# Order of the weight prefetches and their waits on the sync queue, in the conv input projection and the q/k/v projection

A Trainium2 kernel in raw Bass, reviewed for correctness before it was run.

## The reference

~~~python
import jax, jax.numpy as jnp
from jax import lax
import numpy as np
D_MODEL = 1024
BATCH = 1
SEQ = 1024
DEPTH = 2
GRID_W = 64
CTX_LEN = 256
EXPAND = 2
D_INNER = EXPAND * D_MODEL
M_HEADS = 4
M_HEAD_DIM = D_INNER // M_HEADS
CHUNK = 64
N_CONV_LAYERS = (DEPTH + 1) // 2
N_MLSTM_LAYERS = DEPTH // 2
EPS = 1e-6
kernel_name = "hybrid_shortconv_mlstm_dit"
def _rmsnorm(x, g):
    xf = x.astype(jnp.float32)
    y = xf * lax.rsqrt(jnp.mean(xf * xf, axis=-1, keepdims=True) + EPS)
    return (y * g.astype(jnp.float32)).astype(x.dtype)
def _modulate(x, g, shift, scale):
    return _rmsnorm(x, g) * (1 + scale) + shift
def _dwconv3(u, w):
    pad = [(0, 0)] * (u.ndim - 2) + [(1, 1), (0, 0)]
    p = jnp.pad(u, pad)
    return p[..., :-2, :] * w[0] + p[..., 1:-1, :] * w[1] + p[..., 2:, :] * w[2]
def _grid_conv3(u, w):
    b, s, ch = u.shape
    rows = s // GRID_W
    return _dwconv3(u.reshape(b, rows, GRID_W, ch), w).reshape(b, s, ch)
def _shortconv_mixer(h, w_in, w_conv, w_out, conv_fn):
    b_gate, c_gate, u, z = jnp.split(h @ w_in, 4, axis=-1)
    y = b_gate * conv_fn(c_gate * u, w_conv)
    return (y * jax.nn.silu(z)) @ w_out
def _zero_state(b):
    return (jnp.zeros((b, M_HEADS, M_HEAD_DIM, M_HEAD_DIM), jnp.float32),
            jnp.zeros((b, M_HEADS, M_HEAD_DIM), jnp.float32),
            jnp.zeros((b, M_HEADS), jnp.float32))
def _mlstm_scan(q, k, v, ig, lf, state):
    b, nh, t, dh = q.shape
    nc = t // CHUNK
    def to_chunks(a):
        return jnp.moveaxis(a.reshape(b, nh, nc, CHUNK, *a.shape[3:]), 2, 0)
    mask = jnp.tril(jnp.ones((CHUNK, CHUNK), bool))
    def step(carry, xs):
        c_prev, n_prev, m_prev = carry
        qc, kc, vc, ic, fc = xs
        bcum = jnp.cumsum(fc, axis=-1)
        dmat = bcum[..., :, None] - bcum[..., None, :] + ic[..., None, :]
        dmat = jnp.where(mask, dmat, -jnp.inf)
        m_inter = bcum + m_prev[..., None]
        m_j = jnp.maximum(m_inter, dmat.max(-1))
        s = jnp.einsum('bhjd,bhsd->bhjs', qc, kc) * jnp.exp(dmat - m_j[..., None])
        w_inter = jnp.exp(m_inter - m_j)
        num = w_inter[..., None] * jnp.einsum('bhjd,bhde->bhje', qc, c_prev) + jnp.einsum('bhjs,bhse->bhje', s, vc)
        den = w_inter * jnp.einsum('bhjd,bhd->bhj', qc, n_prev) + s.sum(-1)
        h = num / jnp.maximum(jnp.abs(den), jnp.exp(-m_j))[..., None]
        b_last = bcum[..., -1]
        g = b_last[..., None] - bcum + ic
        m_new = jnp.maximum(b_last + m_prev, g.max(-1))
        w_decay = jnp.exp(b_last + m_prev - m_new)
        w_s = jnp.exp(g - m_new[..., None])
        c_new = w_decay[..., None, None] * c_prev + jnp.einsum('bhs,bhsd,bhse->bhde', w_s, kc, vc)
        n_new = w_decay[..., None] * n_prev + jnp.einsum('bhs,bhsd->bhd', w_s, kc)
        return (c_new, n_new, m_new), h
    state, hs = lax.scan(step, state, (to_chunks(q), to_chunks(k), to_chunks(v), to_chunks(ig), to_chunks(lf)))
    h = jnp.moveaxis(hs, 0, 2).reshape(b, nh, t, dh)
    return h, state
def _mlstm_final_state(k, v, ig, lf):
    bcum = jnp.cumsum(lf, axis=-1)
    b_last = bcum[..., -1]
    g = b_last[..., None] - bcum + ig
    m = jnp.maximum(b_last, g.max(-1))
    w = jnp.exp(g - m[..., None])
    return (jnp.einsum('bht,bhtd,bhte->bhde', w, k, v), jnp.einsum('bht,bhtd->bhd', w, k), m)
def _flip_t(a):
    return jnp.flip(a, axis=2)
def _mlstm_inputs(u, w_conv, wq, wk, wv, w_gate, b_gate, conv_fn):
    b, t, _ = u.shape
    u_c = jax.nn.silu(conv_fn(u, w_conv))
    uc_h = u_c.reshape(b, t, M_HEADS, M_HEAD_DIM)
    u_h = u.reshape(b, t, M_HEADS, M_HEAD_DIM)
    q = jnp.einsum('bthd,hde->bthe', uc_h, wq)
    k = jnp.einsum('bthd,hde->bthe', uc_h, wk) * (M_HEAD_DIM ** -0.5)
    v = jnp.einsum('bthd,hde->bthe', u_h, wv)
    gin = jnp.concatenate([q.reshape(b, t, D_INNER), k.reshape(b, t, D_INNER), v.reshape(b, t, D_INNER)], axis=-1)
    gates = (gin @ w_gate + b_gate).astype(jnp.float32).reshape(b, t, 4, M_HEADS)
    gates = jnp.transpose(gates, (2, 0, 3, 1))
    to_bhtd = lambda a: jnp.transpose(a, (0, 2, 1, 3)).astype(jnp.float32)
    return to_bhtd(q), to_bhtd(k), to_bhtd(v), gates, u_c
def _mlstm_mixer(h, w_in, w_conv, wq, wk, wv, w_gate, b_gate, norm_g, skip, w_out, conv_fn, st_f, st_b):
    b, t, _ = h.shape
    u, z, o_pre = jnp.split(h @ w_in, 3, axis=-1)
    q, k, v, g, u_c = _mlstm_inputs(u, w_conv, wq, wk, wv, w_gate, b_gate, conv_fn)
    h_f, st_f = _mlstm_scan(q, k, v, g[0], jax.nn.log_sigmoid(g[1]), st_f)
    h_b, st_b = _mlstm_scan(_flip_t(q), _flip_t(k), _flip_t(v), _flip_t(g[2]),
                            jax.nn.log_sigmoid(_flip_t(g[3])), st_b)
    h_sum = h_f + _flip_t(h_b)
    mu = jnp.mean(h_sum, axis=-1, keepdims=True)
    var = jnp.mean(jnp.square(h_sum - mu), axis=-1, keepdims=True)
    hn = (h_sum - mu) * lax.rsqrt(var + EPS)
    hn = jnp.transpose(hn, (0, 2, 1, 3)).reshape(b, t, D_INNER).astype(h.dtype) * norm_g
    y = jax.nn.sigmoid(o_pre) * hn
    y = (y + skip * u_c) * jax.nn.silu(z)
    return y @ w_out, st_f, st_b
def _mlstm_context_states(h, w_in, w_conv, wq, wk, wv, w_gate, b_gate):
    u = h @ w_in[:, :D_INNER]
    q, k, v, g, _ = _mlstm_inputs(u, w_conv, wq, wk, wv, w_gate, b_gate, _dwconv3)
    st_f = _mlstm_final_state(k, v, g[0], jax.nn.log_sigmoid(g[1]))
    st_b = _mlstm_final_state(_flip_t(k), _flip_t(v), _flip_t(g[2]), jax.nn.log_sigmoid(_flip_t(g[3])))
    return st_f, st_b
def setup_inputs(seed: int = 0) -> dict:
    key = jax.random.key(seed)
    ks = jax.random.split(key, 32)
    f32 = jnp.float32
    nrm = lambda k, shape, scale: jax.random.normal(k, shape, f32) * scale
    nc, nm, h = N_CONV_LAYERS, N_MLSTM_LAYERS, M_HEADS
    f_bias = jnp.linspace(3.0, 6.0, h, dtype=f32)
    b_gate = jnp.concatenate([nrm(ks[20], (nm, h), 0.1), f_bias + nrm(ks[21], (nm, h), 0.1),
                              nrm(ks[22], (nm, h), 0.1), f_bias + nrm(ks[23], (nm, h), 0.1)], axis=-1)
    return {
        "x": nrm(ks[0], (BATCH, SEQ, D_MODEL), 1.0),
        "c": nrm(ks[1], (BATCH, D_MODEL), 1.0),
        "ctx": nrm(ks[2], (BATCH, CTX_LEN, D_MODEL), 1.0),
        "c_ctx": nrm(ks[3], (D_MODEL,), 1.0),
        "norm_g": 1.0 + nrm(ks[4], (DEPTH, D_MODEL), 0.05),
        "mod_w": nrm(ks[5], (DEPTH, D_MODEL, 3 * D_MODEL), 0.5 * D_MODEL ** -0.5),
        "mod_b": nrm(ks[6], (DEPTH, 3 * D_MODEL), 0.02),
        "conv_w_in": nrm(ks[7], (nc, D_MODEL, 4 * D_INNER), D_MODEL ** -0.5),
        "conv_w": nrm(ks[8], (nc, 3, D_INNER), 3 ** -0.5),
        "conv_w_out": nrm(ks[9], (nc, D_INNER, D_MODEL), D_INNER ** -0.5),
        "m_w_in": nrm(ks[10], (nm, D_MODEL, 3 * D_INNER), D_MODEL ** -0.5),
        "m_conv_w": nrm(ks[11], (nm, 3, D_INNER), 3 ** -0.5),
        "m_wq": nrm(ks[12], (nm, h, M_HEAD_DIM, M_HEAD_DIM), M_HEAD_DIM ** -0.5),
        "m_wk": nrm(ks[13], (nm, h, M_HEAD_DIM, M_HEAD_DIM), M_HEAD_DIM ** -0.5),
        "m_wv": nrm(ks[14], (nm, h, M_HEAD_DIM, M_HEAD_DIM), M_HEAD_DIM ** -0.5),
        "m_w_gate": nrm(ks[15], (nm, 3 * D_INNER, 4 * h), 0.3 * (3 * D_INNER) ** -0.5),
        "m_b_gate": b_gate,
        "m_norm_g": 1.0 + nrm(ks[16], (nm, D_INNER), 0.05),
        "m_skip": 1.0 + nrm(ks[17], (nm, D_INNER), 0.1),
        "m_w_out": nrm(ks[18], (nm, D_INNER, D_MODEL), D_INNER ** -0.5),
        "final_g": 1.0 + nrm(ks[19], (D_MODEL,), 0.05),
    }
def reference(x, c, ctx, c_ctx, norm_g, mod_w, mod_b, conv_w_in, conv_w, conv_w_out,
              m_w_in, m_conv_w, m_wq, m_wk, m_wv, m_w_gate, m_b_gate, m_norm_g, m_skip, m_w_out, final_g):
    b = x.shape[0]
    sc = jax.nn.silu(c)
    scc = jax.nn.silu(c_ctx)
    for i in range(DEPTH):
        last = i == DEPTH - 1
        j = i // 2
        shift, scale, gate = jnp.split(sc @ mod_w[i] + mod_b[i], 3, axis=-1)
        hx = _modulate(x, norm_g[i], shift[:, None], scale[:, None])
        if i % 2 == 0:
            x = x + gate[:, None] * _shortconv_mixer(hx, conv_w_in[j], conv_w[j], conv_w_out[j], _grid_conv3)
            if not last:
                shift_c, scale_c, gate_c = jnp.split(scc @ mod_w[i] + mod_b[i], 3, axis=-1)
                hc = _modulate(ctx, norm_g[i], shift_c, scale_c)
                ctx = ctx + gate_c * _shortconv_mixer(hc, conv_w_in[j], conv_w[j], conv_w_out[j], _dwconv3)
        else:
            shift_c, scale_c, gate_c = jnp.split(scc @ mod_w[i] + mod_b[i], 3, axis=-1)
            hc = _modulate(ctx, norm_g[i], shift_c, scale_c)
            if last:
                st_f, st_b = _mlstm_context_states(hc, m_w_in[j], m_conv_w[j], m_wq[j], m_wk[j], m_wv[j],
                                                   m_w_gate[j], m_b_gate[j])
            else:
                yc, st_f, st_b = _mlstm_mixer(hc, m_w_in[j], m_conv_w[j], m_wq[j], m_wk[j], m_wv[j],
                                              m_w_gate[j], m_b_gate[j], m_norm_g[j], m_skip[j], m_w_out[j],
                                              _dwconv3, _zero_state(b), _zero_state(b))
                ctx = ctx + gate_c * yc
            yx, _, _ = _mlstm_mixer(hx, m_w_in[j], m_conv_w[j], m_wq[j], m_wk[j], m_wv[j],
                                    m_w_gate[j], m_b_gate[j], m_norm_g[j], m_skip[j], m_w_out[j],
                                    _grid_conv3, st_f, st_b)
            x = x + gate[:, None] * yx
    return _rmsnorm(x, final_g)
_drawn_inputs = setup_inputs
def setup_inputs(seed=0):
    import zlib
    import numpy as np
    out = dict(_drawn_inputs(seed))
    spreads = {}
    factors = {'ctx': 3.106, 'm_w_gate': 3.678, 'm_norm_g': 8.0, 'm_skip': 4.19}
    for name, (base, spread) in spreads.items():
        noise = np.random.default_rng([zlib.crc32(name.encode()), seed]).standard_normal(out[name].shape)
        drawn = base * np.exp(spread * noise) if base else spread * noise
        out[name] = __import__('jax').numpy.asarray(drawn.astype(out[name].dtype))
    for name, factor in factors.items():
        out[name] = (out[name] * factor).astype(out[name].dtype)
    return out
~~~

## The kernel before

This version passed the check below.

Parts that the change does not touch are left out, as marked.

~~~python
import concourse.bass as bass
from concourse import mybir
from contextlib import ExitStack
D = 1024
DI = 2048
TX = 1024
TC = 256
TT = TX + TC
HEADS = 4
DH = DI // HEADS
ROW = 64
EPS = 1e-6
P = 128
KD = D // P
KI = DI // P
KH = DH // P
NT = TT // P
NTX = TX // P
BANK = 512
GROUPS = [(0, 512), (512, 512), (1024, 256)]
F32 = mybir.dt.float32
F32R = mybir.dt.float32r
ALU = mybir.AluOpType
ACT = mybir.ActivationFunctionType
COL_CONV, COL_MCONV, COL_NORM, COL_SKIP, COL_G, COL_C = 0, 48, 96, 112, 128, 144
# ... lines 26 to 36 left out
def build(nc, io):
    es = ExitStack()
    with es:
        held = []
        def sem(name):
            held.append(nc.alloc_semaphore(name=name))
# ... lines 43 to 47 left out
        def dram(name, shape):
            return nc.dram_tensor(name, shape, F32, kind="Internal").ap()
        keep = {
            "ps": es.enter_context(nc.psum_tensor("ps", [P, 8, BANK], F32)),
            "ident": es.enter_context(nc.sbuf_tensor("ident", [P, P], F32)),
            "par": es.enter_context(nc.sbuf_tensor("par", [P, 160], F32)),
            "mod": es.enter_context(nc.sbuf_tensor("mod", [P, 2, 2, 2, KD], F32)),
# ... lines 55 to 68 left out
        for layer in range(2):
            with ExitStack() as hold:
                h_hi = hold.enter_context(nc.sbuf_tensor(f"h{layer}_hi", [P, KD, TT], F32R))
                h_lo = hold.enter_context(nc.sbuf_tensor(f"h{layer}_lo", [P, KD, TT], F32R))
# ... lines 73 to 79 left out
            if layer == 1:
                with ExitStack() as hold:
                    cols = hold.enter_context(nc.sbuf_tensor("a_cols", [P, NT, 2, HEADS], F32))
                    em = hold.enter_context(nc.sbuf_tensor("em_cols", [P, NTX, 2, HEADS], F32))
                    with ExitStack() as inner:
                        gates = inner.enter_context(nc.sbuf_tensor("gates", [P, TT], F32))
# ... lines 86 to 93 left out
def modulation(nc, sem, keep, scr, io):
    ps, ident, par, mod = keep["ps"], keep["ident"], keep["par"], keep["mod"]
    NCH = 3 * D // BANK
    RING = 3
    with ExitStack() as st:
        sb = lambda n, s, d=F32: st.enter_context(nc.sbuf_tensor(n, s, d))
# ... lines 100 to 176 left out
def norm_phase(nc, sem, keep, scr, io, layer, h_hi, h_lo):
    ps, ident, mod = keep["ps"], keep["ident"], keep["mod"]
    GT = [(0, 4), (4, 4), (8, 2)]
# ... lines 180 to 185 left out
    with ExitStack() as st:
        sb = lambda n, s, d=F32: st.enter_context(nc.sbuf_tensor(f"n{layer}_{n}", s, d))
        x, xn = sb("x", [P, 4, D]), sb("xn", [P, 2, 4, D])
        junk, ss, rt, rs = sb("junk", [P, D]), sb("ss", [P, NT]), sb("rt", [P, NT]), sb("rs", [P, NT])
        hf = sb("hf", [P, 2, BANK])
        s_x = [sem(f"n{layer}_x_loaded{i}") for i in range(4)]
        s_ss, s_ms, s_rt, s_rs, s_xn, s_tr, s_hf, s_hi, s_lo = (sem(f"n{layer}_{n}") for n in (
            "squared", "mean", "root", "rsqrt", "scaled", "turned", "modulated", "hi_made", "lo_made"))
        with nc.Block() as block:
            @block.sync
            def _(sp):
                for t in range(NT):
                    if t >= 4:
                        sp.wait_ge(s_xn, t - 3)
                    sp.dma_start(x[:, t % 4, :], src(t)).then_inc(s_x[t % 4], 16)
            def chunks():
                n = 0
                for g, (t0, nt) in enumerate(GT):
                    for k in range(KD):
                        yield n, g, t0, nt, k
                        n += 1
            @block.scalar
            def _(act):
                def roots(t):
                    act.wait_ge(s_x[t % 4], 16 * (t // 4 + 1))
                    if t:
                        act.wait_ge(s_ss, t)
                    nc.scalar.activation(junk[:, :], x[:, t % 4, :], ACT.Square, accum_out=ss[:, t:t + 1]).then_inc(s_ss, 1)
                    act.wait_ge(s_ms, t + 1)
                    nc.scalar.activation(rt[:, t:t + 1], rs[:, t:t + 1], ACT.Sqrt).then_inc(s_rt, 1)
                for t in range(4):
                    roots(t)
                for n, g, t0, nt, k in chunks():
                    if k < 4 and t0 + nt + k < min(NT, t0 + nt + 4):
                        roots(t0 + nt + k)
                    s = 0 if g < 2 else 1
                    act.wait_ge(s_tr, n + 1)
                    if n >= 2:
                        act.wait_ge(s_lo, n - 1)
                    nc.scalar.activation(hf[:, n % 2, 0:nt * P], ps[:, n % 4, 0:nt * P], ACT.Identity,
                                         bias=mod[:, layer, 1, s, k:k + 1], scale=mod[:, layer, 0, s, k:k + 1]).then_inc(s_hf, 1)
                    act.wait_ge(s_hf, n + 1)
                    nc.scalar.activation(h_hi[:, k, t0 * P:(t0 + nt) * P], hf[:, n % 2, 0:nt * P], ACT.Copy).then_inc(s_hi, 1)
            @block.vector
            def _(dve):
                def scale(t):
                    dve.wait_ge(s_ss, t + 1)
                    nc.vector.tensor_scalar(rs[:, t:t + 1], ss[:, t:t + 1], 1.0 / D, EPS, ALU.mult, ALU.add).then_inc(s_ms, 1)
                    dve.wait_ge(s_rt, t + 1)
                    nc.vector.reciprocal(ss[:, t:t + 1], rt[:, t:t + 1]).then_inc(s_rs, 1)
                    dve.wait_ge(s_rs, t + 1)
                    if t >= 8:
                        dve.wait_ge(s_tr, KD)
                    nc.vector.tensor_scalar(xn[:, (t // 4) % 2, t % 4, :], x[:, t % 4, :], ss[:, t:t + 1], None, ALU.mult).then_inc(s_xn, 1)
                for t in range(4):
                    scale(t)
                for n, g, t0, nt, k in chunks():
                    if k < 4 and t0 + nt + k < min(NT, t0 + nt + 4):
                        scale(t0 + nt + k)
                    dve.wait_ge(s_hi, n + 1)
                    cols = slice(t0 * P, (t0 + nt) * P)
                    nc.vector.tensor_tensor(h_lo[:, k, cols], hf[:, n % 2, 0:nt * P], h_hi[:, k, cols].bitcast(F32), ALU.subtract).then_inc(s_lo, 1)
            @block.tensor
            def _(pe):
                for n, g, t0, nt, k in chunks():
                    if k == 0:
                        pe.wait_ge(s_xn, t0 + nt)
                    if n >= 4:
                        pe.wait_ge(s_hf, n - 3)
                    for i in range(nt):
                        tr = nc.tensor.transpose(ps[:, n % 4, i * P:(i + 1) * P], xn[:, g % 2, i, k * P:(k + 1) * P], ident[:, :])
                    tr.then_inc(s_tr, 1)
def conv_taps(nc, dve, out, x, par, col0, f, s_done, base):
    tap = lambda j: par[:, bass.ds(col0 + j * KI + f, 1)]
    nc.vector.tensor_scalar(out[:, :], x[:, :], tap(1), None, ALU.mult).then_inc(s_done, 1)
    xr, orow = (a[:, 0:TX].rearrange("p (r c) -> p r c", c=ROW) for a in (x, out))
    dve.wait_ge(s_done, base + 1)
    nc.vector.scalar_tensor_tensor(orow[:, :, 1:], xr[:, :, :-1], tap(0), orow[:, :, 1:], ALU.mult, ALU.add).then_inc(s_done, 1)
    nc.vector.scalar_tensor_tensor(out[:, TX + 1:], x[:, TX:TT - 1], tap(0), out[:, TX + 1:], ALU.mult, ALU.add).then_inc(s_done, 1)
    dve.wait_ge(s_done, base + 3)
    nc.vector.scalar_tensor_tensor(orow[:, :, :-1], xr[:, :, 1:], tap(2), orow[:, :, :-1], ALU.mult, ALU.add).then_inc(s_done, 1)
    nc.vector.scalar_tensor_tensor(out[:, TX:TT - 1], x[:, TX + 1:], tap(2), out[:, TX:TT - 1], ALU.mult, ALU.add).then_inc(s_done, 1)
def conv_in_phase(nc, sem, keep, scr, io, h_hi, h_lo):
    ps, par = keep["ps"], keep["par"]
    UNITS = (1, 2, 3, 0)
    U, G = len(UNITS), len(GROUPS)
    CH = U * G
    R = 6
    w_src = io["conv_w_in"][0].rearrange("(k p) n -> p k n", p=P)
    y_dst = scr["yT"].rearrange("(f p) t -> f p t", p=P)
    with ExitStack() as st:
        sb = lambda n, s, d=F32: st.enter_context(nc.sbuf_tensor(f"a0_{n}", s, d))
        raw, w_hi, w_lo = sb("raw", [P, U, KD, P]), sb("w_hi", [P, U, KD, P], F32R), sb("w_lo", [P, U, KD, P], F32R)
        ev = sb("ev", [P, U, TT])
        sg, cu, cv, y = sb("sg", [P, TT]), sb("cu", [P, TT]), sb("cv", [P, TT]), sb("y", [P, TT])
        s_w = [sem(f"a0_w_loaded{q}") for q in range(U)]
        s_hi, s_lo, s_mm, s_ev, s_sg, s_ew, s_y, s_st = (sem(f"a0_{n}") for n in (
            "w_hi_made", "w_lo_made", "chunk_done", "chunk_read", "sigmoid", "mixed", "y_made", "y_stored"))
        EW = 8
        with nc.Block() as block:
            @block.sync
            def _(sp):
                def load(f, q):
                    sp.dma_start(raw[:, q], w_src[:, :, bass.ds(UNITS[q] * DI + f * P, P)]).then_inc(s_w[q], 16)
                def store(f):
                    sp.wait_ge(s_y, f + 1)
                    sp.dma_start(y_dst[bass.ds(f, 1)].rearrange("a p t -> p (a t)"), y[:, :]).then_inc(s_st, 16)
                for q in range(U):
                    load(0, q)
                def step(f, first, last):
                    nxt = f + 1 if first or last else sp.snap(f + 1)
                    if not last:
                        for q in range(U):
                            sp.wait_ge(s_lo, U * f + q + 1)
                            load(nxt, q)
                    if not first:
                        store(f - 1)
                over(sp, KI, step)
                store(KI - 1)
                sp.wait_ge(s_st, 16 * KI)
            @block.tensor
            def _(pe):
                def step(f, first, last):
                    for q in range(U):
                        pe.wait_ge(s_lo, U * f + q + 1)
                        for g, (t0, n) in enumerate(GROUPS):
                            c = q * G + g
                            if not (first and c < R):
                                pe.wait_ge(s_ev, CH * f + c - R + 1)
                            out = ps[:, c % R, 0:n]
                            for k in range(KD):
                                mm = mm3(nc, out, w_hi[:, q, k], w_lo[:, q, k], h_hi[:, k, t0:t0 + n], h_lo[:, k, t0:t0 + n], k == 0, k == KD - 1)
                            mm.then_inc(s_mm, 1)
                over(pe, KI, step, last_differs=False)
            @block.scalar
            def _(act):
                def split(f, q):
                    act.wait_ge(s_w[q], 16 * (f + 1))
                    nc.scalar.activation(w_hi[:, q], raw[:, q], ACT.Copy).then_inc(s_hi, 1)
                for q in range(U):
                    split(0, q)
                def step(f, first, last):
                    for q in range(U):
                        if not first:
                            act.wait_ge(s_ew, EW * (f - 1) + (6, 6, 7, 8)[q])
                        for g, (t0, n) in enumerate(GROUPS):
                            c = q * G + g
                            act.wait_ge(s_mm, CH * f + c + 1)
                            if q == 2:
                                nc.scalar.activation(sg[:, t0:t0 + n], ps[:, c % R, 0:n], ACT.Sigmoid).then_inc(s_sg, 1)
                            nc.scalar.activation(ev[:, q, t0:t0 + n], ps[:, c % R, 0:n], ACT.Copy).then_inc(s_ev, 1)
                        if not last:
                            split(f + 1, q)
                over(act, KI, step)
            @block.vector
            def _(dve):
                def split(f, q, mm=None):
                    dve.wait_ge(s_hi, U * f + q + 1)
                    nc.vector.tensor_tensor(w_lo[:, q], raw[:, q], w_hi[:, q].bitcast(F32), ALU.subtract).then_inc(s_lo, 1)
                for q in range(U):
                    split(0, q)
                def step(f, first, last):
                    if not last:
                        split(f + 1, 0)
                    dve.wait_ge(s_ev, CH * f + 2 * G)
                    nc.vector.tensor_tensor(cu[:, :], ev[:, 0, :], ev[:, 1, :], ALU.mult).then_inc(s_ew, 1)
                    dve.wait_ge(s_ew, EW * f + 1)
                    conv_taps(nc, dve, cv, cu, par, COL_CONV, f, s_ew, EW * f + 1)
                    if not last:
                        split(f + 1, 1)
                    dve.wait_ge(s_ev, CH * f + 3 * G)
                    dve.wait_ge(s_sg, G * (f + 1))
                    dve.wait_ge(s_ew, EW * f + 6)
                    nc.vector.tensor_tensor(ev[:, 2, :], ev[:, 2, :], sg[:, :], ALU.mult).then_inc(s_ew, 1)
                    dve.wait_ge(s_ew, EW * f + 7)
                    nc.vector.tensor_tensor(cv[:, :], cv[:, :], ev[:, 2, :], ALU.mult).then_inc(s_ew, 1)
                    if not last:
                        split(f + 1, 2)
                    dve.wait_ge(s_ev, CH * (f + 1))
                    dve.wait_ge(s_ew, EW * f + 8)
                    if not first:
                        dve.wait_ge(s_st, 16 * f)
                    nc.vector.tensor_tensor(y[:, :], cv[:, :], ev[:, 3, :], ALU.mult).then_inc(s_y, 1)
                    if not last:
                        split(f + 1, 3)
                over(dve, KI, step)
def lstm_in_phase(nc, sem, keep, scr, io, h_hi, h_lo):
    ps, par = keep["ps"], keep["par"]
    U = 3
    GR = (GROUPS, GROUPS[:2], GROUPS[:2])
    CH = sum(len(g) for g in GR)
    FIRST = (0, 3, 5)
    R = CH
    w_src = io["m_w_in"][0].rearrange("(k p) n -> p k n", p=P)
    by_tile = lambda a: a.rearrange("(f p) t -> f p t", p=P)
    dst = [by_tile(scr[n]) for n in ("uT", "ucT", "ymul", "yadd")]
    with ExitStack() as st:
        sb = lambda n, s, d=F32: st.enter_context(nc.sbuf_tensor(f"a1_{n}", s, d))
        raw, w_hi, w_lo = sb("raw", [P, U, KD, P]), sb("w_hi", [P, U, KD, P], F32R), sb("w_lo", [P, U, KD, P], F32R)
        u, cv, sc, uc = sb("u", [P, TT]), sb("cv", [P, TT]), sb("sc", [P, TT]), sb("uc", [P, TT])
        z, sz, so, mul, add = (sb(n, [P, TX]) for n in ("z", "sz", "so", "mul", "add"))
        out_tiles = (u, uc, mul, add)
        s_w = [sem(f"a1_w_loaded{q}") for q in range(U)]
        s_hi, s_lo, s_mm, s_ev, s_cv, s_scv, s_ew, s_st = (sem(f"a1_{n}") for n in (
            "w_hi_made", "w_lo_made", "chunk_done", "chunk_read", "conv_round", "conv_sigmoid", "mixed", "stored"))
        s_uo = sem("a1_u_stored")
        EW = 5
        with nc.Block() as block:
            @block.sync
            def _(sp):
                def load(f, q):
                    sp.dma_start(raw[:, q], w_src[:, :, bass.ds(q * DI + f * P, P)]).then_inc(s_w[q], 16)
                def store(f):
                    sp.wait_ge(s_ev, CH * f + 3)
                    sp.dma_start(dst[0][bass.ds(f, 1)].rearrange("a p t -> p (a t)"), u[:, :]).then_inc(s_uo, 16)
                    sp.wait_ge(s_ew, EW * (f + 1))
                    for i in range(1, 4):
                        sp.dma_start(dst[i][bass.ds(f, 1)].rearrange("a p t -> p (a t)"), out_tiles[i][:, :]).then_inc(s_st, 16)
                for q in range(U):
                    load(0, q)
                def step(f, first, last):
                    nxt = f + 1 if first or last else sp.snap(f + 1)
                    if not last:
                        for q in range(U):
                            sp.wait_ge(s_lo, U * f + q + 1)
                            load(nxt, q)
                    if not first:
# ... lines 413 to 418 left out
            def _(pe):
                def step(f, first, last):
                    for q in range(U):
                        pe.wait_ge(s_lo, U * f + q + 1)
                        for g, (t0, n) in enumerate(GR[q]):
                            c = FIRST[q] + g
# ... lines 425 to 442 left out
                    for g, (t0, n) in enumerate(GR[0]):
                        act.wait_ge(s_mm, CH * f + g + 1)
                        nc.scalar.activation(u[:, t0:t0 + n], ps[:, g, 0:n], ACT.Copy).then_inc(s_ev, 1)
                    if not last:
                        split(f + 1, 0)
                    act.wait_ge(s_cv, 5 * (f + 1))
                    if not first:
                        act.wait_ge(s_ew, EW * f)
                    nc.scalar.activation(sc[:, :], cv[:, :], ACT.Sigmoid).then_inc(s_scv, 1)
                    for g, (t0, n) in enumerate(GR[1]):
                        c = FIRST[1] + g
                        act.wait_ge(s_mm, CH * f + c + 1)
                        nc.scalar.activation(sz[:, t0:t0 + n], ps[:, c, 0:n], ACT.Sigmoid).then_inc(s_scv, 1)
                        nc.scalar.activation(z[:, t0:t0 + n], ps[:, c, 0:n], ACT.Copy).then_inc(s_ev, 1)
                    if not last:
                        split(f + 1, 1)
                    for g, (t0, n) in enumerate(GR[2]):
                        c = FIRST[2] + g
                        act.wait_ge(s_mm, CH * f + c + 1)
                        nc.scalar.activation(so[:, t0:t0 + n], ps[:, c, 0:n], ACT.Sigmoid).then_inc(s_ev, 1)
                    if not last:
                        split(f + 1, 2)
                over(act, KI, step)
            @block.vector
            def _(dve):
                def split(f, q):
                    dve.wait_ge(s_hi, U * f + q + 1)
                    nc.vector.tensor_tensor(w_lo[:, q], raw[:, q], w_hi[:, q].bitcast(F32), ALU.subtract).then_inc(s_lo, 1)
                for q in range(U):
                    split(0, q)
                def step(f, first, last):
                    dve.wait_ge(s_ev, CH * f + 3)
                    if not first:
                        dve.wait_ge(s_ew, EW * f)
                    conv_taps(nc, dve, cv, u, par, COL_MCONV, f, s_cv, 5 * f)
                    if not last:
                        split(f + 1, 0)
                    dve.wait_ge(s_cv, 5 * (f + 1))
                    dve.wait_ge(s_scv, 3 * f + 1)
                    if not first:
                        dve.wait_ge(s_st, 48 * f)
                    nc.vector.tensor_tensor(uc[:, :], cv[:, :], sc[:, :], ALU.mult).then_inc(s_ew, 1)
                    dve.wait_ge(s_ev, CH * f + 5)
                    dve.wait_ge(s_scv, 3 * f + 3)
                    nc.vector.tensor_tensor(z[:, :], z[:, :], sz[:, :], ALU.mult).then_inc(s_ew, 1)
                    if not last:
                        split(f + 1, 1)
                    dve.wait_ge(s_ew, EW * f + 2)
                    nc.vector.scalar_tensor_tensor(add[:, :], uc[:, 0:TX], par[:, bass.ds(COL_SKIP + f, 1)], z[:, :], ALU.mult, ALU.mult).then_inc(s_ew, 1)
                    dve.wait_ge(s_ev, CH * (f + 1))
                    nc.vector.scalar_tensor_tensor(mul[:, :], so[:, :], par[:, bass.ds(COL_NORM + f, 1)], z[:, :], ALU.mult, ALU.mult).then_inc(s_ew, 2)
                    if not last:
                        split(f + 1, 2)
                over(dve, KI, step)
def qkv_phase(nc, sem, keep, scr, io, gates):
    ps = keep["ps"]
    UN = 6
    RS = 3
    EB = 2
    G = len(GROUPS)
    CH = UN * EB * G
    R = 4
    TILES = UN * EB
    RT = 3
    XS = 4
    SCALE = float(DH) ** -0.5
    w_src = [io[n][0].rearrange("h (k p) e -> h p k e", p=P) for n in ("m_wq", "m_wk", "m_wv")]
    x_src = [scr[n].rearrange("(f p) t -> f p t", p=P) for n in ("ucT", "uT")]
    dst = scr["qkvT"].rearrange("m (f p) t -> m f p t", p=P)
    KINDS = (0, 2, 1, 3)
    with ExitStack() as st:
        sb = lambda n, s, d=F32: st.enter_context(nc.sbuf_tensor(f"q_{n}", s, d))
        raw, w_hi, w_lo = sb("raw", [P, RS, KH, EB * P]), sb("w_hi", [P, RS, KH, EB * P], F32R), sb("w_lo", [P, RS, KH, EB * P], F32R)
        xr = sb("xr", [P, XS, TT])
        x_hi, x_lo = sb("x_hi", [P, 2, KH, TT], F32R), sb("x_lo", [P, 2, KH, TT], F32R)
        wg = sb("wg", [P, 3, HEADS * KH, 4 * HEADS])
        wgp = sb("wgp", [P, TILES, P])
        tile = sb("tile", [P, RT, TT])
        bg = sb("bg", [P, 1])
        s_w = [sem(f"q_w_loaded{i}") for i in range(RS)]
        s_xr = [sem(f"q_x_loaded{i}") for i in range(XS)]
        s_st = [sem(f"q_tile_stored{i}") for i in range(RT)]
        s_hi, s_lo, s_xhi, s_xlo, s_mm, s_ev, s_g, s_gr, s_wg, s_wgz, s_wgp = (sem(f"q_{n}") for n in (
            "w_hi_made", "w_lo_made", "x_hi_made", "x_lo_made", "chunk_done", "chunk_read",
            "gates_done", "gates_read", "gate_w_loaded", "gate_w_cleared", "gate_w_placed"))
        def xwhich(h, j):
            return x_src[j // KH][bass.ds(h * KH + j % KH, 1)].rearrange("a p t -> p (a t)")
        with nc.Block() as block:
            @block.sync
            def _(sp):
                def load_w(h, n):
                    m, e0 = n // 2, (n % 2) * EB * P
                    sp.dma_start(raw[:, n % RS], w_src[m][bass.ds(h, 1), :, :, e0:e0 + EB * P].rearrange("a p k e -> p (a k) e")).then_inc(s_w[n % RS], 16)
                def load_x(h, j):
                    sp.dma_start(xr[:, j % XS], xwhich(h, j)).then_inc(s_xr[j % XS], 16)
                for j in range(KH):
                    load_x(0, j)
                load_w(0, 0)
                sp.dma_start(wg[:, :, :, :], io["m_w_gate"][0].rearrange("(m f p) c -> p m f c", m=3, p=P)).then_inc(s_wg, 16)
                for q, kind in enumerate(KINDS):
                    sp.dma_start(bg[32 * kind:32 * kind + HEADS, :], io["m_b_gate"][0, q * HEADS:(q + 1) * HEADS].rearrange("(h o) -> h o", o=1)).then_inc(s_wg, 16)
                load_w(0, 1)
                load_w(0, 2)
                for j in range(KH, 2 * KH):
                    sp.wait_ge(s_xlo, j - KH + 1)
                    load_x(0, j)
                def step(h, first, last):
                    for n in range(UN):
                        if n + RS < UN or not last:
                            sp.wait_ge(s_lo, UN * h + n + 1)
                            if n + RS < UN:
                                load_w(h, n + RS)
                            else:
                                load_w(h + 1, n + RS - UN)
                        if n == 1 and not last:
                            for j in range(KH):
                                sp.wait_ge(s_xlo, 8 * h + KH + j + 1)
                                load_x(h + 1, j)
                        for e in range(EB):
                            t = n * EB + e
                            sp.wait_ge(s_ev, CH * h + (t + 1) * G)
                            sp.dma_start(dst[n // 2][bass.ds(h * KH + t % KH, 1)].rearrange("a p t -> p (a t)"), tile[:, t % RT, :]).then_inc(s_st[t % RT], 16)
                    if not last:
                        for j in range(KH, 2 * KH):
                            sp.wait_ge(s_xlo, 8 * (h + 1) + j - KH + 1)
                            load_x(h + 1, j)
                over(sp, HEADS, step)
                for i in range(RT):
                    sp.wait_ge(s_st[i], 16 * HEADS * TILES // RT)
            def gate_products(pe, h, c):
                t, g = c // G, c % G
                t0, n = GROUPS[g]
                pe.wait_ge(s_ev, CH * h + c + 1)
                mm = nc.tensor.matmul(ps[:, R + g, 0:n], wgp[:, t, :], tile[:, t % RT, t0:t0 + n], start=(t == 0), stop=(t == TILES - 1))
                mm.then_inc(s_g, 1)
            @block.tensor
            def _(pe):
                LAG = 2
                def step(h, first, last):
                    for n in range(UN):
                        pe.wait_ge(s_lo, UN * h + n + 1)
                        src = 0 if n < 4 else 1
                        if n == 0:
                            pe.wait_ge(s_xlo, 8 * h + KH)
                        if n == 4:
                            pe.wait_ge(s_xlo, 8 * h + 2 * KH)
                        for e in range(EB):
                            for g, (t0, nn) in enumerate(GROUPS):
                                c = (n * EB + e) * G + g
                                if not (first and c < R):
                                    pe.wait_ge(s_ev, CH * h + c - R + 1)
                                for k in range(KH):
                                    mm = mm3(nc, ps[:, c % R, 0:nn], w_hi[:, n % RS, k, e * P:(e + 1) * P], w_lo[:, n % RS, k, e * P:(e + 1) * P],
                                             x_hi[:, src, k, t0:t0 + nn], x_lo[:, src, k, t0:t0 + nn], k == 0, k == KH - 1)
                                mm.then_inc(s_mm, 1)
                                if c >= LAG:
                                    if c == LAG:
                                        pe.wait_ge(s_wgp, 12 * (h + 1))
                                        if not first:
                                            pe.wait_ge(s_gr, G * h)
                                    gate_products(pe, h, c - LAG)
                    for c in range(CH - LAG, CH):
                        gate_products(pe, h, c)
                over(pe, HEADS, step, last_differs=False)
            @block.scalar
            def _(act):
                def split_w(h, n):
                    act.wait_ge(s_w[n % RS], 32 * h + 16 * (n // RS + 1))
                    nc.scalar.activation(w_hi[:, n % RS], raw[:, n % RS], ACT.Copy).then_inc(s_hi, 1)
                def split_x(h, j):
                    act.wait_ge(s_xr[j % XS], 32 * h + 16 * (j // XS + 1))
                    nc.scalar.activation(x_hi[:, j // KH, j % KH, :], xr[:, j % XS, :], ACT.Copy).then_inc(s_xhi, 1)
                for j in range(KH):
                    split_x(0, j)
                for n in range(RS):
                    split_w(0, n)
                for j in range(KH, 2 * KH):
                    split_x(0, j)
                def step(h, first, last):
                    for n in range(UN):
                        for c in range(n * EB * G, (n + 1) * EB * G):
                            t, g = c // G, c % G
                            t0, nn = GROUPS[g]
                            act.wait_ge(s_mm, CH * h + c + 1)
                            if g == 0 and not (first and t < RT):
                                act.wait_ge(s_st[t % RT], 16 * ((TILES // RT) * h + t // RT))
                                act.wait_ge(s_g, CH * h + (t - RT + 1) * G)
                            nc.scalar.activation(tile[:, t % RT, t0:t0 + nn], ps[:, c % R, 0:nn], ACT.Copy,
                                                 scale=SCALE if n // 2 == 1 else 1.0).then_inc(s_ev, 1)
                        if n + RS < UN:
                            split_w(h, n + RS)
                        elif not last:
                            split_w(h + 1, n + RS - UN)
                        if n == 1 and not first:
                            for j in range(KH, 2 * KH):
                                split_x(h, j)
                        if n == 4 and not last:
                            for j in range(KH):
                                split_x(h + 1, j)
                over(act, HEADS, step)
            @block.vector
            def _(dve):
                def split_w(h, n):
                    dve.wait_ge(s_hi, UN * h + n + 1)
                    nc.vector.tensor_tensor(w_lo[:, n % RS], raw[:, n % RS], w_hi[:, n % RS].bitcast(F32), ALU.subtract).then_inc(s_lo, 1)
                def split_x(h, j):
                    dve.wait_ge(s_xhi, 8 * h + j + 1)
                    a = (slice(None), j // KH, j % KH)
                    nc.vector.tensor_tensor(x_lo[a], xr[:, j % XS, :], x_hi[a].bitcast(F32), ALU.subtract).then_inc(s_xlo, 1)
                def place(h):
                    for m in range(3):
                        for q, kind in enumerate(KINDS):
                            nc.vector.tensor_copy(wgp[:, KH * m:KH * (m + 1), 32 * kind:32 * kind + HEADS],
                                                  wg[:, m, bass.ds(h * KH, KH), q * HEADS:(q + 1) * HEADS]).then_inc(s_wgp, 1)
                nc.vector.memset(wgp[:, :, :], 0.0).then_inc(s_wgz, 1)
                nc.vector.memset(gates[:, :], 0.0).then_inc(s_wgz, 1)
                for j in range(KH):
                    split_x(0, j)
                split_w(0, 0)
                dve.wait_ge(s_wgz, 2)
                dve.wait_ge(s_wg, 80)
                place(0)
                split_w(0, 1)
                split_w(0, 2)
                for j in range(KH, 2 * KH):
                    split_x(0, j)
                def step(h, first, last):
                    for n in range(UN):
                        if n + RS < UN:
                            split_w(h, n + RS)
                        elif not last:
                            split_w(h + 1, n + RS - UN)
                        if n == 1 and not first:
                            for j in range(KH, 2 * KH):
# ... lines 677 to 690 left out
def gate_phase(nc, sem, keep, scr, io, gates, cols, em):
    ps, ident = keep["ps"], keep["ident"]
    with ExitStack() as st:
        sb = lambda n, s, d=F32: st.enter_context(nc.sbuf_tensor(f"g_{n}", s, d))
# ... lines 695 to 702 left out
        X, C = slice(0, TX), slice(TX, TT)
# ... lines 704 to 774 left out
def attention_phase(nc, sem, keep, scr, io, cols, em):
    ps, ident = keep["ps"], keep["ident"]
    NG = 2
    JT = BANK // P
    FULL, DIAG = BANK, BANK + P
    PT = 4 * FULL + 4 * FULL + 4 * DIAG
    NV = KH * 3
    VCH = [(0, 4), (4, 4), (8, 2)]
# ... lines 783 to 799 left out
    NS = len(subs(0))
    NC_ = NT
    with ExitStack() as st:
        sb = lambda n, s, d=F32: st.enter_context(nc.sbuf_tensor(f"b_{n}", s, d))
# ... lines 804 to 827 left out
        VAT = {1: [0], 2: [1], 3: [2], 4: [3], 5: [4, 5], 6: [6, 7], 7: [8, 9], 8: [10, 11]}
        TAT = (1, 2, 3, 4)
# ... lines 830 to 833 left out
        with nc.Block() as block:
# ... lines 835 to 885 left out
            def _(pe):
# ... lines 887 to 894 left out
                def run(h, g, first, last, first_head, last_head):
# ... lines 896 to 901 left out
                    for c, t in enumerate(order):
# ... lines 903 to 913 left out
                        if g == 0:
                            for v in VAT.get(c, ()):
# ... lines 916 to 919 left out
                                if v:
                                    pe.wait_ge(s_vlo, NV * h + v)
                                elif not first_head:
                                    pe.wait_ge(s_nrm, 3 * n)
                                for i in range(nt):
# ... lines 925 to 927 left out
                    for j in range(JT):
                        J = JT * g + j
                        for d in range(2):
                            keys = [(t, where[(t, d)] + j * P) for t in (NTX, NTX + 1)]
                            for t, dd, off in pieces[4:]:
                                if dd is None:
                                    if t == J:
                                        keys.append((t, off + (j * P if d == 0 else BANK)))
                                    elif (t < J) == (d == 0):
                                        keys.append((t, off + j * P))
                                elif dd == d:
                                    keys.append((t, off + j * P))
                            b = 4 + 2 * (j % 2) + d
# ... lines 941 to 1180 left out
def out_phase(nc, sem, keep, scr, io, layer):
# ... lines 1182 to 1185 left out
    WR = 3
# ... lines 1187 to 1190 left out
    H = D // BANK
    with ExitStack() as st:
        sb = lambda n, s, d=F32: st.enter_context(nc.sbuf_tensor(f"c{layer}_{n}", s, d))
# ... lines 1194 to 1326 left out
INS = ["x", "c", "ctx", "c_ctx", "norm_g", "mod_w", "mod_b", "conv_w_in", "conv_w", "conv_w_out", "m_w_in", "m_conv_w",
       "m_wq", "m_wk", "m_wv", "m_w_gate", "m_b_gate", "m_norm_g", "m_skip", "m_w_out", "final_g"]
def kernel(**inputs):
# ... lines 1330 to 1334 left out
    for name in INS:
        a = np.ascontiguousarray(inputs[name])
        arrays[f"in_{name}"] = a
        io[name] = nc.dram_tensor(f"in_{name}", a.shape, mybir.dt.from_np(a.dtype), kind="ExternalInput").ap()
    io["out"] = nc.dram_tensor("out_0", (1, TX, D), F32, kind="ExternalOutput").ap()
# ... lines 1340 to 1343 left out
~~~

## The change

The change regroups the weight prefetches that the sync engine issues. In `conv_in_phase` the last two of the four weight units are loaded together behind one wait on `s_lo` instead of two. In `qkv_phase` the prefetches of units 4 and 5 of a head are issued as a pair once unit 2 has been split, so that one later wait covers both raw slots. The data, the slots and the completion semaphores stay the same.

~~~diff
--- before.py
+++ after.py
@@ -295,9 +295,12 @@
                 def step(f, first, last):
                     nxt = f + 1 if first or last else sp.snap(f + 1)
                     if not last:
                         for q in range(U):
-                            sp.wait_ge(s_lo, U * f + q + 1)
+                            if q < U - 2:
+                                sp.wait_ge(s_lo, U * f + q + 1)
+                            elif q == U - 2:
+                                sp.wait_ge(s_lo, U * f + U)
                             load(nxt, q)
                     if not first:
                         store(f - 1)
                 over(sp, KI, step)
@@ -549,12 +552,14 @@
                 def step(h, first, last):
                     for n in range(UN):
                         if n + RS < UN or not last:
                             sp.wait_ge(s_lo, UN * h + n + 1)
-                            if n + RS < UN:
+                            if n + RS >= UN:
+                                load_w(h + 1, n + RS - UN)
+                            elif n != 1:
                                 load_w(h, n + RS)
-                            else:
-                                load_w(h + 1, n + RS - UN)
+                                if n == 2:
+                                    load_w(h, n + RS - 1)
                         if n == 1 and not last:
                             for j in range(KH):
                                 sp.wait_ge(s_xlo, 8 * h + KH + j + 1)
                                 load_x(h + 1, j)
~~~

## The check

The check is the build for the chip, then a run in the instruction-level simulator with its race detector on. The run must end, and the outputs must be finite and agree with the reference within bounds. The ways it can end:

A. it passes
B. a data race: two accesses to the same memory (SBUF, PSUM or DRAM) that nothing orders, a PSUM bank conflict among them
C. a semaphore race: a wait that different increments can meet, or an increment or clear that is not ordered with a wait and can change what the wait sees
D. deadlock or hang: instructions wait on each other for ever, whether the build finds the cycle, the simulator stops, or the run times out
E. NaN or inf turns up in an output or on the way
F. wrong values: finite, but they differ from the reference by more than the check allows
G. a read of memory that was never written or still holds another tile's data, or an access out of bounds
H. the build refuses the kernel: no space, an operand or instruction that the hardware rules do not allow, or a check of the builder such as low-precision accumulation
I. the chip stops the program with an error

## The review, before the run

**conv_in_phase, raw slots.** `raw[:, q]` is read by ScalarE (`w_hi`) and then by VectorE (`w_lo`), which waits on `s_hi` and increments `s_lo`. VectorE splits in the order q = 0..3, so `sp.wait_ge(s_lo, U * f + U)` implies that units 2 and 3 of step f have both been read. Loading q = 3 with no wait of its own is therefore ordered. No data race here.

**conv_in_phase, progress.** Only the load of (f+1, 2) moves later, to the wait that (f+1, 3) already had. The value 4f+4 is reached by `split(f, 3)`, which VectorE runs at the end of step f-1, or in the prologue for f = 0. That split needs load (f, 3), issued in sync step f-1. The `y` before it needs `s_st >= 16*(f-1)`, and those stores are issued by the end of sync step f-1. Nothing needs load (f+1, 2) before 4f+4 is reached. Safe.

**qkv_phase, slots and counts.** Units 5 and 4 go to slots 2 and 1, each with its own `s_w`. Both loads follow `s_lo >= 6h+3`, so units 1 and 2 have been read. Each slot still receives two loads per head, which matches `32 * h + 16 * (n // RS + 1)`. Issuing 5 before 4 is harmless because the semaphores are separate. No race and no miscount.

**qkv_phase, progress.** This place deserves the least trust. `load_w(h, 4)` used to be issued in sync iteration n = 1, before that iteration's x loads. It is now issued in iteration n = 2, after them and after the stores of tiles 2 and 3. What sits between is:

`sp.wait_ge(s_xlo, 8 * h + KH + j + 1)` then `load_x(h + 1, j)`, under `if n == 1 and not last`.

Head 0:
- The prologue has already run `split_x(0, 4..7)`, so `s_xlo` reaches 8 without any step work.
- The stores of tiles 2 and 3 need neither unit 4 nor unit 5.
- Sync reaches n = 2 and issues loads 5 and 4, and ScalarE's `split_w(0, 4)` proceeds. Head 0 completes.

Head 1 (not first, not last):
- `s_xlo` stands at 12: 8 from head 0, plus `split_x(1, 0..3)` made during head 0.
- Sync at n = 1 passes `s_lo >= 8`, since `split_w(1, 1)` belongs to head 0's step. It skips the weight load and waits for `s_xlo >= 13`, which is `split_x(1, 4)`.
- ScalarE after the chunks of n = 1 runs `split_w(h, n + RS)`, that is `split_w(1, 4)`, and only then `if n == 1 and not first: ... split_x(h, j)`.
- `split_w(1, 4)` waits for `s_w[1] >= 32 + 32 = 64`. The loads issued on that semaphore are (0,1), (0,4) and (1,1), so it stands at 48.
- The fourth load, (1,4), is the one sync issues at n = 2, behind `s_xlo >= 16`.

So sync waits for `split_x(1, 4)`, VectorE's half of that waits for ScalarE's half, ScalarE is held at `split_w(1, 4)`, and that split waits for a load that sync has not issued. VectorE has the same order and blocks on `s_hi >= 11`. TensorE can run ahead only until its `s_ev` waits stop it. No other increment of `s_w[1]` or `s_xlo` exists to break the cycle. The Trainium skill's page on debugging hangs names unsatisfiable semaphore waits as a usual cause of a kernel-level hang.

**Before the hang.** Head 0 and the earlier phases keep their ordering. `w_hi` slot 1 is rewritten only after the `s_mm` waits of the n = 1 chunks. Shapes, dtypes, allocations and numerics are untouched, so the builder has no new operand or space problem.

Chances: A 2, B 1, C 1, D 95, E 0, F 0, G 0, H 1, I 0.

Forecast: D

## The result

The version deadlocked.

~~~text
DeadlockException: Deadlock detected!
simulate(): machine quiescent with 39 timeline(s) still parked — deadlock:
  core 0 I-11820: parked on SemWait { wait: SyncWait { sync_type: semaphore, id: 113, ant_name: Some("q_x_lo_made"), wait_mode: sem_ge_reg, wait_value: None, wait_reg: Some("SP_tmp_3892") }, receive_overhead_ns: 0 }
  core 0 I-11849: parked on DeviceAcquire { device: Engine { engine: DVE, component: WAIT_STAGE }, role: OTHER, parts: DeviceParts { mask: 65535, mode: 0 } }
  core 0 I-4928: parked on DeviceAcquire { device: Engine { engine: PE, component: WAIT_STAGE }, role: OTHER, parts: DeviceParts { mask: 65535, mode: 0 } }
  core 0 I-4928: parked on SemWait { wait: SyncWait { sync_type: semaphore, id: 115, ant_name: Some("q_chunk_read"), wait_mode: sem_ge_reg, wait_value: None, wait_reg: Some("PE_tmp_4925") }, receive_overhead_ns: 29 }
  core 0 I-4930: parked on DeviceAcquire { device: Engine { engine: PE, component: WAIT_STAGE }, role: OTHER, parts: DeviceParts { mask: 65535, mode: 0 } }
  core 0 I-4931: parked on DeviceAcquire { device: Engine { engine: PE, component: WAIT_STAGE }, role: OTHER, parts: DeviceParts { mask: 65535, mode: 0 } }
  core 0 I-4932: parked on DeviceAcquire { device: Engine { engine: PE, component: WAIT_STAGE }, role: OTHER, parts: DeviceParts { mask: 65535, mode: 0 } }
  core 0 I-4933: parked on DeviceAcquire { device: Engine { engine: PE, component: WAIT_STAGE }, role: OTHER, parts: DeviceParts { mask: 65535, mode: 0 } }
  core 0 I-4934: parked on DeviceAcquire { device: Engine { engine: PE, component: WAIT_STAGE }, role: OTHER, parts: DeviceParts { mask: 65535, mode: 0 } }
  core 0 I-4935: parked on DeviceAcquire { device: Engine { engine: PE, component: WAIT_STAGE }, role: OTHER, parts: DeviceParts { mask: 65535, mode: 0 } }
  core 0 I-4936: parked on DeviceAcquire { device: Engine { engine: PE, component: WAIT_STAGE }, role: OTHER, parts: DeviceParts { mask: 65535, mode: 0 } }
  core 0 I-5524: parked on SemWait { wait: SyncWait { sync_type: semaphore, id: 101, ant_name: Some("q_w_loaded1
~~~

## The repair

A later version passed the same check. Against the failing version:

~~~diff
--- before.py
+++ after.py
@@ -546,25 +546,27 @@
                     sp.dma_start(bg[32 * kind:32 * kind + HEADS, :], io["m_b_gate"][0, q * HEADS:(q + 1) * HEADS].rearrange("(h o) -> h o", o=1)).then_inc(s_wg, 16)
                 load_w(0, 1)
                 load_w(0, 2)
                 for j in range(KH, 2 * KH):
                     sp.wait_ge(s_xlo, j - KH + 1)
                     load_x(0, j)
                 def step(h, first, last):
                     for n in range(UN):
                         if n + RS < UN or not last:
-                            sp.wait_ge(s_lo, UN * h + n + 1)
+                            if n != 2:
+                                sp.wait_ge(s_lo, UN * h + (n + 1 if n != 1 else 3))
                             if n + RS >= UN:
                                 load_w(h + 1, n + RS - UN)
-                            elif n != 1:
+                            elif n == 1:
+                                load_w(h, 5)
+                                load_w(h, 4)
+                            elif n != 2:
                                 load_w(h, n + RS)
-                                if n == 2:
-                                    load_w(h, n + RS - 1)
                         if n == 1 and not last:
                             for j in range(KH):
                                 sp.wait_ge(s_xlo, 8 * h + KH + j + 1)
                                 load_x(h + 1, j)
                         for e in range(EB):
                             t = n * EB + e
                             sp.wait_ge(s_ev, CH * h + (t + 1) * G)
                             sp.dma_start(dst[n // 2][bass.ds(h * KH + t % KH, 1)].rearrange("a p t -> p (a t)"), tile[:, t % RT, :]).then_inc(s_st[t % RT], 16)
                     if not last:
~~~

## Why

The fault is the place to which `load_w(h, 4)` moved on the sync queue. In the version that passed, sync iteration n = 1 ran `load_w(h, n + RS)`, which is unit 4, and then the x loads under `if n == 1 and not last`. After the change, `elif n != 1` skips that load, and `if n == 2: load_w(h, n + RS - 1)` issues it one iteration later. The wait `sp.wait_ge(s_xlo, 8 * h + KH + j + 1)` now comes before the load of unit 4.

The code order in step h, for a head that is neither first nor last, is as follows.

- Sync: the `s_xlo` waits and x loads of n = 1, then the stores of tiles 2 and 3, then at n = 2 `load_w(h, 5)` and `load_w(h, 4)`.
- ScalarE: the chunks of n = 1, then `split_w(h, 4)`, then `split_x(h, 4)` to `split_x(h, 7)`.
- VectorE: `split_w(h, 4)`, then the same four `split_x` calls, each half waiting on ScalarE's half.

Head 0 gets through because the prologue already splits x blocks 4 to 7, so `s_xlo` reaches 8 without any step work.

In head 1, `s_xlo` stands at 12: eight from head 0's blocks, plus `split_x(1, 0)` to `split_x(1, 3)`, whose ScalarE halves come at n = 4 of head 0. Sync at n = 1 waits for 13, which is VectorE's half of `split_x(1, 4)`.

Both engines must first pass `split_w(1, 4)`. ScalarE waits there for `s_w[1]` to reach 32 + 32 = 64. Only (0,1), (0,4) and (1,1) have been issued on that semaphore, so it stands at 48. The fourth load sits behind sync's `s_xlo` wait. Sync therefore waits for a split behind ScalarE's wait, and ScalarE waits for a load behind sync's wait. VectorE is caught between them, waiting for `s_hi` to reach 11.

The x data are not missing: the end of sync's head 0 step issues `load_x(1, 4)` to `load_x(1, 7)`. Only program order blocks the split.

TensorE follows. Twelve chunks of head 1 have been copied out, so `s_ev` stops at 36 + 12 = 48. TensorE's `gate_products` call for chunk 12 needs 49.

The message agrees: it shows waits on `q_x_lo_made` (register `SP_tmp_3892`), `q_chunk_read` (register `PE_tmp_4925`) and `q_w_loaded1`, and VectorE's wait stage occupied.

In the repair, `elif n == 1:` with `load_w(h, 5)` and `load_w(h, 4)` removes the fault, because the load of unit 4 again precedes the x waits; the load of unit 5, which followed them in the original, now precedes them too. The wait becomes `s_lo >= 6h + 3`, which proves that slots 1 and 2 have been read. `split_w(h, 2)` reaches that value in the prologue for head 0 and at n = 5 of the previous head otherwise, so the wait needs nothing from the current step. This cures the cycle, and each load still stands behind a wait that covers its slot. `if n != 2` and `elif n != 2` only remove the wait and loads that n = 2 no longer needs.

The regrouped waits in `conv_in_phase` are untouched by the repair and stand in the repaired version, which passed, so they are not the cause. The pairing of units 4 and 5, and issuing 5 before 4, also survive.

The message is cut off and gives no head number, so head 1 comes from counting in the code. The bodies of `over` and of VectorE's `split_x` loop are left out. The register-held wait values fit a looped middle head, but do not prove which trip it was.

## On a chip

The same cycle would be expected to hang the chip until the execution timeout, because the engines' own instruction order and semaphore counts form it, not a rule of the checker. This rests on the code and on the Trainium skill's page "Debugging Trainium Hangs", which lists unsatisfiable semaphore waits as a cause of hangs; no chip run is shown.

## The review in hindsight

The review named the cause and chose the right letter. The deciding step was to list what sync now runs between the old and new places of the unit 4 load, and then to count for head 1 separately from head 0: "`split_w(1, 4)` waits for `s_w[1] >= 32 + 32 = 64`", against a semaphore that "stands at 48".

Head 0 alone would have looked safe, because its x splits are in the prologue. The prediction that TensorE stops at its `s_ev` waits is borne out by the `q_chunk_read` line. Clearing `conv_in_phase` is borne out by the repaired version, which keeps its regrouped waits and passed.

## What to carry to other kernels

When a load is moved later on an in-order queue, list every wait it now stands behind, and check whether any of them needs work that a consumer does only after using that load. Waits that cover each slot's readers and unchanged increment totals bear on overwrites and miscounts, but they say nothing about progress. Count a middle trip of the loop as well as the first: here the prologue hid the cycle in head 0, and it closed in head 1. To merge two waits, strengthening the earlier one is an alternative to delaying its load; check that its value can be reached without anything queued behind that wait, as it can in the repair.
